# A change to a kernel

A Trainium2 kernel in raw Bass. Each change is traced through the code before it is run; then its result is given, and at the end why.

## The inputs

From the reference program:

~~~python
D_MODEL = 1024
BATCH = 1
SEQ = 1024
DEPTH = 1
CHUNK = 64
D_MLSTM = D_MODEL // 2
D_POOL = D_MODEL - D_MLSTM
N_HEADS = 4
HEAD_DIM = D_MLSTM // N_HEADS
CONV_WIDTH = 4
POOL_WINDOWS = (2, 4, 8, 16)
N_POOL_GROUPS = len(POOL_WINDOWS)
POOL_GROUP_DIM = D_POOL // N_POOL_GROUPS
N_EXPERT_GROUPS = 4
EXPERTS_PER_GROUP = 8
N_EXPERTS = N_EXPERT_GROUPS * EXPERTS_PER_GROUP
TOP_K = 2
D_EXPERT = D_MODEL // 2
MOE_BLOCK = 128
EPS = 1e-6
COL_U = 0
COL_V = COL_U + D_MLSTM
COL_O = COL_V + D_MLSTM
COL_I = COL_O + D_MLSTM
COL_F = COL_I + N_HEADS
COL_P = COL_F + N_HEADS
IN_COLS = COL_P + D_POOL
N_MIXERS = 3
N_HEADS_2 = 16
HEAD_DIM_2 = D_MODEL // N_HEADS_2
Q_BLOCK = 128
SG_CHUNK = 128
SG_WIDTH = D_MODEL
SG_GROUPS = 8
SG_GROUP_DIM = SG_WIDTH // SG_GROUPS
CONV_WIDTH_2 = 31
D_FF = 4 * D_MODEL
N_A = (DEPTH + 2) // N_MIXERS
N_B = (DEPTH + 1) // N_MIXERS
N_C = DEPTH // N_MIXERS
_drawn_inputs = setup_inputs
def setup_inputs(seed=0):
    out = dict(first_inputs(seed))
    for name, value in second_inputs(seed + 1).items():
        if name != "x":
            out[name + "_2"] = value
    return out
def setup_inputs(seed=0):
    import zlib
    import numpy as np
    out = dict(_drawn_inputs(seed))
    spreads = {}
    factors = {'b_igate': 200.0,
     'mlstm_norm_g': 3.845,
     'b_pool': 3.77,
     'b_router_group': 4.393,
     'b_router_expert': 4.141,
     'final_g': 2.733,
     'norm_mix_2': 7.982,
     'fox_q_norm_2': 8.0,
     'fox_k_norm_2': 8.0,
     'norm_mlp_2': 8.0}
    for name, (base, spread) in spreads.items():
        noise = np.random.default_rng([zlib.crc32(name.encode()), seed]).standard_normal(out[name].shape)
        drawn = base * np.exp(spread * noise) if base else spread * noise
        out[name] = jnp.asarray(drawn.astype(out[name].dtype))
    for name, factor in factors.items():
        out[name] = (out[name] * factor).astype(out[name].dtype)
    return out
~~~

## The kernel

This version passes the check below. Parts that the changes do not touch are left out, as marked.

~~~python
from contextlib import ExitStack
import concourse.bass as bass
from concourse import mybir
F32 = mybir.dt.float32
F32R = mybir.dt.float32r
I32 = mybir.dt.int32
U32 = mybir.dt.uint32
BF16 = mybir.dt.bfloat16
ALU = mybir.AluOpType
ACT = mybir.ActivationFunctionType
X = mybir.AxisListType.X
P = 128
S = 1024
D = 1024
TT = S // P
KT = D // P
# ... lines 17 to 28 left out
DE = 512
JT = DE // P
MINB = S * 2 // P
MAXB = S * 2 // P + NE
HF = 16
# ... lines 34 to 37 left out
LATE = 6 * D + 2 * P
def build(nc, a, out):
    top = ExitStack()
    with top:
        def sbuf(ctx, name, shape, dt=F32):
            return ctx.enter_context(nc.sbuf_tensor(name, shape, dt))
        sems = []
        def phase(f, *more, free=True):
            def sem(name):
                sems.append(nc.alloc_semaphore(name))
                return sems[-1]
            f(nc, a, sbuf, sem, psum, bank, ident, ones, mhalf, mods, *more)
            if free:
                nc.clear_and_free_semaphores(sems)
                nc.all_engine_barrier()
                sems.clear()
        psum = top.enter_context(nc.psum_tensor("psum", [P, 8, HALF], F32))
        bank = [psum[:, i, :] for i in range(8)]
        ident = sbuf(top, "ident", [P, P])
        ones = sbuf(top, "ones", [P, P])
        mhalf = sbuf(top, "minus_half", [P, 1])
        mods = nc.dram_tensor("modulation_rows", [12, D], F32, kind="Internal").ap()
        normed_dram = nc.dram_tensor("normed_rows", [S, D], F32, kind="Internal").ap()
        moe_dram = nc.dram_tensor("expert_rows", [MAXB * P, D], F32, kind="Internal").ap()
        f_dram = nc.dram_tensor("log_forget_sums", [HF, S], F32, kind="Internal").ap()
        heads_dram = nc.dram_tensor("heads_outputs", [D, S], F32, kind="Internal").ap()
        rows_dram = (nc.dram_tensor("decay_rows", [TT, HM * P], F32, kind="Internal").ap(),
                     nc.dram_tensor("inter_rows", [TT, HM * P], F32, kind="Internal").ap(),
                     nc.dram_tensor("state_decays", [1, TT * HM], F32, kind="Internal").ap())
        x1_dram = nc.dram_tensor("first_residual", [S, D], F32, kind="Internal").ap()
        x2_dram = nc.dram_tensor("second_residual", [S, D], F32, kind="Internal").ap()
        x3_dram = nc.dram_tensor("third_residual", [S, D], F32, kind="Internal").ap()
        parts = nc.dram_tensor("hidden_parts", [7, FF // (4 * P), P, 2, HALF], F32, kind="Internal").ap()
        stored = nc.alloc_semaphore("heads_stored")
        gated = nc.alloc_semaphore("w_out_gated")
        arena = (nc.sbuf_base + 31) // 32 * 32
        def place(name, kb, shape, dt=F32):
            return nc.alloc_sbuf_tensor_at(name, shape, dt, offset=arena + int(kb * 1024))
        grow = place("fox_gate_row", 34, [P, D])
        o_ahead = [place(f"fox_out_o_{k}", kb, [P, D]) for k, kb in enumerate((70, 78, 38, 46, 54, 62, 86))]
        w_ahead = [place(f"fox_w_out_{k}", kb, [P, D]) for k, kb in enumerate((74, 82, 42, 50, 58, 66))]
        with ExitStack() as xs:
            chosen = (sbuf(xs, "group_logits", [P, TT, 8]), sbuf(xs, "group_max", [P, TT, 8]), sbuf(xs, "expert_max", [P, TT, 8]),
                      sbuf(xs, "expert_onehot", [P, 2, TT, NE], BF16), sbuf(xs, "membership", [P, TT, NE], BF16), sbuf(xs, "iota_32", [P, NE]))
            late_at = (nc.sbuf_base + 31) // 32 * 32
            picks = nc.alloc_sbuf_tensor_at("shift_picks", [32 + KT, D], F32R, offset=late_at + 12 * D)
            first_raw = [place(f"first_w_{m}", 34.5 + 16 * n, [P, KT * DE]) for n, m in enumerate(("gate", "up", "down"))]
            first_in = [nc.alloc_semaphore(f"first_{m}_loaded") for m in ("gate", "up", "down")]
            masks = [nc.alloc_sbuf_tensor_at(f"{n}_bf16", [P, P], BF16, offset=late_at + 24 * D + 4 * P + 2 * P * i) for i, n in enumerate(("ones", "preceding"))]
            phase(mixer, x1_dram, normed_dram, moe_dram, rows_dram, chosen, picks, first_raw, first_in, masks)
            late = sbuf(xs, "late_rows", [P, LATE])
            shift_parts = nc.alloc_sbuf_tensor_at("shift_parts", [32 + KT, P], F32R, offset=late_at + 24 * D + 4 * P)
            rows_i = sbuf(xs, "slot_rows", [P, 2, TT], I32)
            gate2 = sbuf(xs, "token_gates", [P, TT, 2])
# ... lines 92 to 99 stand in the diff
    w_in_pk = w_in.rearrange("(p k) n -> p k n", k=KT)
    DM = HM * P
    decay_dram, inter_dram, aprev_dram = rows_dram
    gl8, gm8, em8, oh, mem, io = chosen
    with ExitStack() as ctx:
# ... lines 105 to 119 left out
        stat = sbuf(ctx, "x_stat", [P, TT, 2])
# ... lines 121 to 144 left out
        xr = sgo
        hrow, gain, shift = ucT[:, 0:2, :], ucT[:, 2, :], zrow[0:1, 1, :]
        ones_at = sbuf(ctx, "shift_selector", [1, 32 + 2 * KT])
        shift_parts = sbuf(ctx, "mix_shift_parts", [32 + KT, P], F32R)
# ... lines 149 to 163 left out
        s_sq, s_e, s_rs, s_sc, s_tr, s_hh, s_hl = [sem("y_" + n) for n in
# ... lines 165 to 185 left out
        grow = wb[:, 1].rearrange("p k t -> p (k t)")
# ... lines 187 to 226 left out
        with nc.Block() as block:
# ... lines 228 to 917 left out
            def _(pe):
# ... lines 919 to 1064 left out
                for i in range(TT + 3):
# ... lines 1066 to 1142 left out
                    if i == 0:
                        pe.wait_ge(p_ev, 2 * HM)
                        keep_busy(pe, bank[7], ident, 6)
                    if i == 1:
                        keep_busy(pe, bank[7], ident, 3)
                    if i < TT:
                        pe.wait_ge(c_hn, i + 1)
# ... lines 1150 to 1156 stand in the diff
        bexp = sbuf(ctx, "block_expert", [1, MAXB], I32)
        npair = sbuf(ctx, "block_pairs", [1, 1], I32)
        WE = KT * DE
        raw_space = sbuf(ctx, "w_raw_space", [P, 3 * WE + 64])
        raw = dict(zip(("gate", "up", "down"), first_raw))
# ... lines 1162 to 1165 left out
        def load(sp, kind, e):
            sp.dma_start(raw[kind][:], dram[kind][bass.ds(e, 1)].rearrange("o p n -> (o p) n")).then_inc(ld[kind], 16)
        with ExitStack() as c2:
# ... lines 1169 to 1206 left out
            tob = sbuf(c2, "block_tokens", [P, 2, TT, MAXB], F32R)
            turned = psum[:, 0:2, :].rearrange("p b n -> p (b n)")
            s_ix, s_tr, s_hh, s_hl = [sem("b_" + n) for n in ("index", "turned", "h_high", "h_low")]
            s_wh, s_wl, s_us = [sem("b_" + n) for n in ("w_high", "w_low", "w_used")]
            s_sg, s_gg, s_gt, s_gh, s_gl, s_ob = [sem("b_" + n) for n in ("silu", "gated", "gatedT", "g_high", "g_low", "out_copied")]
# ... lines 1212 to 1216 left out
            grow = late[:, 0:D]
# ... lines 1218 to 1225 stand in the diff
            def gate_at(n):
# ... lines 1227 to 1251 left out
            with nc.Block() as block:
                @block.sync
                def _(sp):
# ... lines 1255 to 1279 left out
                    def loads(n, u, left):
                        if left >= 1:
# ... lines 1282 to 1286 left out
                            else:
                                sp.wait_ge(s_wl, gate_at(n + 1) * 2 + 2)
                                sp.sem_inc(s_own2, 1)
                                sp.dma_start(raw["gate"][:], dram["down"][bass.ds(e1, 1)].rearrange("o p n -> (o p) n")).then_inc(ld["gate"], 16)
# ... lines 1291 to 1296 stand in the diff
                    sp.wait_ge(t_cz, 5)
                    for r in (0, 32):
# ... lines 1299 to 1304 stand in the diff
                    pool.iota(part[:], [[0, 1]], base=0, channel_multiplier=P, allow_small_or_imprecise_dtypes=True).then_inc(t_c, 1)
                    pool.iota(iblk[:], [[P, MAXB]], base=0, channel_multiplier=0, allow_small_or_imprecise_dtypes=True).then_inc(t_c, 1)
                    pool.iota(tok[:], [[P, TT]], base=0, channel_multiplier=1, allow_small_or_imprecise_dtypes=True).then_inc(t_c, 1)
                    pool.iota(ipos[:], [[1, P]], base=0, channel_multiplier=0, allow_small_or_imprecise_dtypes=True).then_inc(t_c, 1)
                    pool.iota(iop[:], [[2 * P, MAXB // 2]], base=0, channel_multiplier=0, allow_small_or_imprecise_dtypes=True).then_inc(t_c, 1)
                    pool.memset(slots[:, MAXB:MAXB + 1], 0).then_inc(t_c, 1)
                    pool.wait_ge(t_oh, 1)
                    pool.tensor_tensor(tob[:, 0], ohb[:, 0], over(tok[:], MAXB), ALU.mult).then_inc(t_tob, 1)
                    pool.wait_ge(t_sl, 1)
                    for m in range(3):
                        if m == 2:
                            pool.wait_ge(t_np, 1)
                            pool.wait_ge(s_tr, 1)
                        pool.indirect_dma_start(xg[:, m % 2, :], None, normed_dram,
                                                bass.IndirectOffsetOnAxis(ap=slots[:, m:m + 1], axis=0)).then_inc(s_x[m % 2], 16)
                    def gather(n, u, left):
                        if left >= 2:
                            v = 1 - u
                            pool.wait_ge(s_tr, n + 2)
                            pool.tensor_copy(idx[:, v:v + 1], slots[:, bass.ds(n + 3, 1)]).then_inc(s_ix, 1)
                            pool.wait_ge(s_ix, n + 1)
                            pool.sem_inc(s_own, 1)
                            pool.indirect_dma_start(xg[:, v, :], None, normed_dram,
                                                    bass.IndirectOffsetOnAxis(ap=idx[:, v:v + 1], axis=0)).then_inc(s_x[v], 16)
# ... lines 1329 to 1492 left out
                def _(dve):
# ... lines 1494 to 1497 left out
                    def gated(m, s):
# ... lines 1499 to 1558 left out
                    def step(n, u, left):
# ... lines 1560 to 1567 left out
                        if left >= 1:
                            gated(n + 1, up_at(n + 1))
# ... lines 1570 to 1573 left out
                        if left == 0:
# ... lines 1575 to 1577 left out
                            dve.tensor_tensor(ob[:, u, :], psum[:, 5:7, :].rearrange("p b n -> p (b n)"), grow, ALU.mult).then_inc(s_ob, 1)
                    over_blocks(dve, step)
def keep_busy(pe, out, ident, n):
    for _ in range(n):
        ins = pe.matmul(out.rearrange("p (j t) -> p j t", t=P), ident[:], ident[:].unsqueeze(1).to_broadcast([P, HALF // P, P]), start=True, stop=True)
    return ins
def split_mm(pe, out, stationary, moving, start, stop):
    (sh, sl), (mh, ml) = stationary, moving
# ... lines 1586 to 1592 stand in the diff
        hTh = sbuf(outer, "fox_hT_high", [P, KT, S], F32R)
        hTl = sbuf(outer, "fox_hT_low", [P, KT, S], F32R)
        with ExitStack() as c2:
# ... lines 1596 to 1606 left out
            stat = sbuf(c2, "join_stat", [P, TT, 4])
# ... lines 1608 to 1615 left out
            F = late[:, 0:2 * S].rearrange("p (h s) -> p h s", h=2)
            pe_ = late[:, 2 * S:2 * S + 11 * P]
            po_ = late[:, 2 * S + 11 * P:2 * S + 26 * P]
            o = late[:, 2 * S + 26 * P:3 * S + 26 * P]
# ... lines 1620 to 1631 stand in the diff
            pTh = sbuf(c2, "probsT_high", [P, 2, HALF], F32R)
            pTl = sbuf(c2, "probsT_low", [P, 2, HALF], F32R)
# ... lines 1634 to 1646 stand in the diff
            s_la = sem("v_last")
            turned = [psum[:, b:b + 2, :].rearrange("p b (k t) -> p (b k) t", t=P) for b in (0, 2)]
# ... lines 1649 to 1683 left out
            with nc.Block() as block:
                @block.sync
                def _(sp):
# ... lines 1687 to 1692 left out
                    def forget(i, h):
# ... lines 1694 to 1703 stand in the diff
                        sp.dma_start(f_dram[:, at], fr[:, 1, :]).then_inc(s_fst, 16)
# ... lines 1705 to 1718 stand in the diff
                    for r in range(2):
# ... lines 1720 to 1737 stand in the diff
                    store(7)
                    weights(4)
                    for i in range(PAIRS):
# ... lines 1741 to 1746 left out
                        if i == PAIRS - 1:
                            sp.wait_ge(s_pj, 2 * NT)
                            sp.dma_start(grow[:], mods[6 + GATE_A:7 + GATE_A, :].to_broadcast([P, D])).then_inc(s_wa, 16)
                            for k in range(6):
                                sp.dma_start(w_ahead[k][:], w_out[k * P:(k + 1) * P, :]).then_inc(s_wa, 16)
                            sp.wait_ge(s_st, 16 * (PAIRS - 1))
                            for k in range(7):
                                sp.dma_start(o_ahead[k][:], o_dram[k * P:(k + 1) * P, :]).then_inc(s_ah, 16)
                        sp.wait_ge(s_o, 8 * i + 8)
                        sp.dma_start(o_dram[i * P:(i + 1) * P, :], o[:]).then_inc(s_st, 16)
                    sp.wait_ge(s_ah, 112)
# ... lines 1758 to 1768 stand in the diff
                        pool.tensor_scalar(stat[:, t, 0:1], stat[:, t, 0:1], 1.0, EPS, ALU.mult, ALU.add).then_inc(s_v1, 1)
                        pool.wait_ge(s_v1, 2 * t + 2)
                        pool.tensor_tensor(stat[:, t, 1:2], stat[:, t, 1:2], stat[:, t, 2:3], ALU.add).then_inc(s_v2, 1)
                        pool.wait_ge(s_v2, t + 1)
                        pool.tensor_tensor(stat[:, t, 2:4], stat[:, t, 0:2], mhalf[:].to_broadcast([P, 2]), ALU.pow).then_inc(s_rt, 1)
                    def root(m):
                        if not 0 <= m < NB:
                            return
                        pool.wait_ge(s_ss, m + 1)
                        pool.tensor_scalar(ss[:, m % 2, :], ss[:, m % 2, :], 1.0 / DH, EPS, ALU.mult, ALU.add).then_inc(s_e, 1)
# ... lines 1779 to 1808 stand in the diff
                    root(4)
                    root(5)
                    root(6)
                    root(7)
                    root(8)
                    for n in range(3 * QUADS, NG + QUADS, QUADS):
                        root(n // 2 + 3)
                        root(n // 2 + 4)
                @block.tensor
                def _(pe):
                    def turn_rows(t):
                        if t == 0:
                            pe.wait_ge(s_cl, 1)
                        if t >= 2:
                            pe.wait_ge(s_hl, t - 1)
                        for hf in range(2):
# ... lines 1825 to 1831 stand in the diff
                        if c >= 1:
# ... lines 1833 to 1916 left out
                    def turn_batch(m):
                        if not 0 <= m < NB:
                            return
                        z = z_batch[m]
                        if z >= 2:
                            pe.wait_ge(s_hi, z - 1)
                            pe.wait_ge(s_lo, z - 1)
                        pe.wait_ge(s_qn, m + 1)
                        for x in range(2):
                            for u in range(2):
# ... lines 1927 to 1954 stand in the diff
                    logits(0, 0)
# ... lines 1956 to 1961 left out
                    turn_batch(3)
# ... lines 1963 to 2095 left out
                def _(act):
                    def high_weights(m):
                        i, c = divmod(m, 2)
                        if m >= 1:
                            act.wait_ge(s_w, 48 * m)
                        if i >= 1:
                            act.wait_ge(s_pj, 2 * (TT * i - 1) + c + 1)
                        act.activation(wh[:, 4 * c:4 * c + 4, 0:W3], w[:], ACT.Copy).then_inc(s_wh, 1)
                    def exp(n, u):
# ... lines 2105 to 2108 left out
                        act.activation(probs(n, u), probs(n, u), ACT.Exp, scale=-1.0, bias=mn[:, j % 4:j % 4 + 1],
                                       accum_out=rs[:, j % 4:j % 4 + 1]).then_inc(s_ex, 1)
                    def high_probs(n, b):
                        if not 0 <= n < NG:
                            return
                        z, y = z_block[n, b], y_block[n, b]
# ... lines 2115 to 2121 stand in the diff
                    def copy_out(n):
                        if not 0 <= n < NG:
# ... lines 2124 to 2126 left out
                        if g == 0 and h == 0 and i >= 1:
                            act.wait_ge(s_st, 16 * i)
                        half = (n % 2) * 2 * P
                        act.activation(o[rows[h], 2 * g * P:2 * (g + 1) * P], bank[7][rows[1 - h], half:half + 2 * P], ACT.Copy).then_inc(s_oc, 1)
                    def rows_out(q):
                        if not 0 <= q < NT:
# ... lines 2133 to 2138 stand in the diff
                            act.activation(lz[:, t, :], bank[4][:, W3:W3 + HF], ACT.Copy).then_inc(s_lz, 1)
                        act.activation(qk[:, q % 4, :], bank[4][:, 0:2 * P], ACT.Copy).then_inc(s_raw, 1)
                        act.activation(va[:, i % 2, t, :].rearrange("p (a d) -> p a d", d=DH)[:, 0:4:3, :],
                                       bank[4][:, 2 * P:W3].rearrange("p (h d) -> p h d", d=DH), ACT.Copy).then_inc(s_vh, 1)
                    def square(m):
# ... lines 2144 to 2148 left out
                        act.activation(sq[:], qk[:, 2 * (m % 2):2 * (m % 2) + 2, :], ACT.Square).then_inc(s_sq, 1)
                    def high_batch(m):
                        if not 0 <= m < NB:
                            return
                        i, c = divmod(m, 4)
                        z = z_batch[m]
                        at = slice(2 * c * P, 2 * (c + 1) * P)
                        src = bank[5 + z % 2]
# ... lines 2157 to 2162 stand in the diff
                            ins = act.activation(kh[i % 2][rows[1 - h], h, at], src[rows[h], 2 * P:HALF], ACT.Copy, scale=gq[rows[h], 1:2])
                        ins.then_inc(s_hi, 1)
# ... lines 2165 to 2171 stand in the diff
                    def square_joined(t):
# ... lines 2173 to 2183 stand in the diff
                    def forget_ln(c):
                        act.wait_ge(s_fe, c + 1)
                        act.activation(fr[:, 1, :], fr[:, 1, :], ACT.Ln, bias=1.0).then_inc(s_fl, 1)
                    def high_forget():
                        act.wait_ge(s_wf, 32)
                        for m in range(2):
                            ins = act.activation(wh[:, 4 * m:4 * m + 4, W3:W3 + HF], wf[:, 4 * m:4 * m + 4, :], ACT.Copy)
                        ins.then_inc(s_wfh, 1)
                    act.wait_ge(s_ct, 1)
                    act.activation(shift_parts[:], bank[6][0:32 + KT, 0:P], ACT.Copy).then_inc(s_ch, 1)
                    high_weights(0)
                    square_joined(0)
# ... lines 2196 to 2237 stand in the diff
                    forget_exp(0)
                    forget_ln(0)
                    rows_out(6)
                    high_batch(1)
                    high_weights(2)
                    rows_out(7)
                    square(3)
                    high_batch(2)
# ... lines 2246 to 2248 left out
                    high_weights(3)
# ... lines 2250 to 2252 left out
                    rows_out(8)
                    high_probs(0, 0)
                    high_batch(3)
# ... lines 2256 to 2333 left out
                    for n in range(3 * QUADS, NG + QUADS, QUADS):
# ... lines 2335 to 2368 left out
                        high_batch(n // 2 + 4)
                @block.vector
                def _(dve):
# ... lines 2372 to 2375 left out
                    def forgotten(n, u):
# ... lines 2377 to 2383 left out
                        if u == 0 and g == 2 and i == 0:
# ... lines 2385 to 2390 stand in the diff
                                                 1.0, -NEG, ALU.add, ALU.min, mn[:, j % 4:j % 4 + 1]).then_inc(s_add, 1)
# ... lines 2392 to 2418 left out
                    def v_low(q):
                        if not 0 <= q < NT:
                            return
                        i, t = divmod(q, TT)
                        dve.wait_ge(s_vh, q + 1)
                        v = va[:, i % 2, t, :].rearrange("p (a d) -> p a d", d=DH)
                        dve.tensor_tensor(v[:, 1:3, :], bank[4][:, 2 * P:W3].rearrange("p (h d) -> p h d", d=DH), v[:, 0:4:3, :].bitcast(F32), ALU.subtract).then_inc(s_vl, 1)
                    def sums(m):
                        if not 0 <= m < NB:
                            return
                        dve.wait_ge(s_sq, m + 1)
                        if m >= 2:
                            dve.wait_ge(s_qn, m - 1)
                        dve.tensor_reduce(ss[:, m % 2, :], sq[:].rearrange("p t (x d) -> p (t x) d", d=DH), X, ALU.add).then_inc(s_ss, 1)
# ... lines 2433 to 2438 left out
                    def low_batch(m):
                        if not 0 <= m < NB:
                            return
                        i, c = divmod(m, 4)
                        z = z_batch[m]
                        at = slice(2 * c * P, 2 * (c + 1) * P)
                        src = bank[5 + z % 2]
                        dve.wait_ge(s_hi, z + 1)
                        if m == 0:
                            dve.wait_ge(s_c, 1)
                        if m == 4:
                            dve.wait_ge(s_kz, 1)
                        for h in range(2):
                            dve.scalar_tensor_tensor(qs[i % 2][rows[1 - h], h, at], src[rows[h], 0:2 * P], gq[rows[h], 2:3],
                                                     qs[i % 2][rows[h], h, at].bitcast(F32), ALU.mult, ALU.subtract)
                            ins = dve.scalar_tensor_tensor(kl[i % 2][rows[h], h, at], src[rows[h], 2 * P:HALF], gq[rows[h], 1:2],
# ... lines 2455 to 2479 stand in the diff
                            dve.wait_ge(s_fst, 16 * c)
# ... lines 2481 to 2501 left out
                    def gated(k):
                        dve.wait_ge(s_wa, 112)
                        dve.tensor_tensor(w_ahead[k][:], w_ahead[k][:], grow[:], ALU.mult).then_inc(s_wg, 1)
                    dve.wait_ge(s_ch, 1)
                    dve.tensor_tensor(shift_parts[32:32 + KT, :], bank[6][32:32 + KT, 0:P], shift_parts[32:32 + KT, :].bitcast(F32), ALU.subtract).then_inc(s_cl, 1)
                    low_weights(0)
                    first_result(0)
                    second_result(0)
                    final_scaled(0)
                    first_result(1)
                    second_result(1)
# ... lines 2513 to 2565 stand in the diff
                    v_low(6)
                    forget_sums(0)
                    normed(2)
                    low_batch(1)
                    low_weights(2)
                    sums(3)
# ... lines 2572 to 2579 left out
                    v_low(7)
# ... lines 2581 to 2793 left out
    scale = place("n_scale", 62, [P, D])
    xr = [place(f"x3_rows{i}", kb, [P, D]) for i, kb in enumerate((70, 74, 78, 58))]
    gain = place("n_gain", 82, [P, D])
    shift = place("n_shift", 86, [P, D])
    junk = place("n_square", 34, [P, D])
    stat = place("n_stat", 206, [P, TT, 2])
# ... lines 2800 to 2852 left out
    slots = [0, 1, 3, 4, 5, 6, 7, 8, 2, 9]
# ... lines 2854 to 2874 left out
        before = [b for b in range(c) if bank_of(b) == bank_of(c)]
        return before[-1] if before else None
    def unit_before(i):
        before = [b for b in range(i) if unit_bank[b] == unit_bank[i]]
# ... lines 2879 to 2882 left out
        at = slice(t * P, (t + 1) * P)
# ... lines 2884 to 3521 left out
            def scaled_rows(t):
                dve.wait_ge(n_rs, t + 1)
                if t == 5:
                    dve.wait_ge(s_xst[3], 16)
                    dve.wait_ge(n_sc, 4)
                if t >= 6:
                    dve.wait_ge(n_tr, unit_of["t3", t - 6] + 1)
                    dve.wait_ge(n_t, 4 * (t - 6) + 3)
                dve.scalar_tensor_tensor(rows_of(t)[:], xr[x_of(t)][:], stat[:, t, 1:2], gain[:], ALU.mult, ALU.mult).then_inc(n_sc, 1)
                dve.wait_ge(n_sc, t + 1)
                dve.tensor_tensor(rows_of(t)[:], rows_of(t)[:], shift[:], ALU.add).then_inc(n_sh, 1)
# ... lines 3533 to 3818 left out
~~~

## The check

Each version is built for the chip and then run in the instruction-level simulator with its race detector on. The run must end, and the outputs must be finite and agree with the reference within bounds. A version can fail by a data race, a semaphore race, a deadlock, NaN or inf, wrong values, a read of memory that it has not written, or a refusal by the build. The simulator fills memory that was never written with NaN and refuses most reads of bytes that still belong to an earlier tile.

## Change 1, to the kernel above

~~~diff
--- before.py
+++ after.py
@@ -92,8 +92,9 @@
             w_qkv = sbuf(xs, "w_qkv", [P, KT // 2, 3 * P])
             idb = sbuf(xs, "ident_bf16", [P, P], BF16)
             cm = sbuf(xs, "causal_bf16", [P, P], BF16)
-            phase(moe, x1_dram, normed_dram, moe_dram, late, rows_i, gate2, w_qkv, idb, cm, picks, chosen, first_raw, first_in, masks)
-            phase(attention, x1_dram, moe_dram, x2_dram, f_dram, heads_dram, late, rows_i, gate2, w_qkv, idb, cm, stored, gated, grow, o_ahead, w_ahead, picks, shift_parts, free=False)
+            x_rest = nc.alloc_sbuf_tensor_at("first_residual_rows", [P, TT - 2, D], F32, offset=204288)
+            phase(moe, x1_dram, normed_dram, moe_dram, late, rows_i, gate2, w_qkv, idb, cm, picks, chosen, first_raw, first_in, masks, x_rest)
+            phase(attention, x1_dram, moe_dram, x2_dram, f_dram, heads_dram, late, rows_i, gate2, w_qkv, idb, cm, stored, gated, grow, o_ahead, w_ahead, picks, shift_parts, x_rest, free=False)
         phase(fox_out_mlp, place, x2_dram, heads_dram, x3_dram, parts, stored, gated, grow, o_ahead, w_ahead, out)
 def mixer(nc, a, sbuf, sem, psum, bank, ident, ones, mhalf, mods, x1_dram, normed_dram, moe_dram, rows_dram, chosen, picks, first_raw, first_in, masks):
     w_in = a["w_in"][0]
@@ -1150,7 +1151,7 @@
                         for h in range(HM):
                             ins = pe.transpose(bank[2][:, h * P:(h + 1) * P], hn[:, h * P:(h + 1) * P], ident[:])
                         ins.then_inc(c_h, 1)
-def moe(nc, a, sbuf, sem, psum, bank, ident, ones, mhalf, mods, x1_dram, normed_dram, moe_dram, late, rows_i, gate2, w_qkv, idb, cm, picks, chosen, first_raw, first_in, masks):
+def moe(nc, a, sbuf, sem, psum, bank, ident, ones, mhalf, mods, x1_dram, normed_dram, moe_dram, late, rows_i, gate2, w_qkv, idb, cm, picks, chosen, first_raw, first_in, masks, x_rest):
     gl8, gm8, em8, oh, mem, io = chosen
     with ExitStack() as ctx:
         slots = sbuf(ctx, "slots", [P, MAXB + 1], I32)
@@ -1218,8 +1219,8 @@
             w_pk = a["fox_w_in_2"][0].rearrange("(p k) n -> p k n", k=KT)
             s_x = [sem("b_gather0"), sem("b_gather1")]
             s_out = [sem("b_store0"), sem("b_store1")]
-            t_c, t_rk, t_ch, t_bt, t_be, t_np, t_row, t_oh, t_sl, t_st, t_go, t_ex, t_x1, t_tob = [sem("t_" + n) for n in
-                ("consts", "ranks", "chain", "experts_turned", "block_experts", "pairs", "rows", "onehots", "slots", "slots_ready", "gate_in", "exps", "residual", "block_tokens")]
+            t_c, t_rk, t_ch, t_bt, t_be, t_np, t_row, t_oh, t_sl, t_st, t_go, t_ex, t_x1, t_tob, t_xr = [sem("t_" + n) for n in
+                ("consts", "ranks", "chain", "experts_turned", "block_experts", "pairs", "rows", "onehots", "slots", "slots_ready", "gate_in", "exps", "residual", "block_tokens", "x_rest")]
             HW_ = WE // 2
             def over(x, n):
                 return x.unsqueeze(len(x.shape)).to_broadcast([*x.shape, n])
@@ -1291,6 +1292,8 @@
                     over_blocks(sp, loads)
                     for g in range(3):
                         sp.dma_start(w_qkv[:, :, g * P:(g + 1) * P], w_pk[:, 0:4, g * D:g * D + P]).then_inc(t_wq, 16)
+                    for t in range(2, TT):
+                        sp.dma_start(x_rest[:, t - 2, :], x1_dram[t * P:(t + 1) * P, :]).then_inc(t_xr, 16)
                     sp.wait_ge(t_fg, 2)
                     for t in range(2):
                         sp.dma_start(late[:, (4 + t) * D:(5 + t) * D], x1_dram[t * P:(t + 1) * P, :]).then_inc(t_x1, 16)
@@ -1299,6 +1302,7 @@
                         sp.dma_start(late[:, 6 * D + r:6 * D + r + KT], mods[6 + SHIFT_A:7 + SHIFT_A, :].rearrange("o (p k) -> (o p) k", k=KT)).then_inc(t_x1, 16)
                     sp.wait_ge(t_wq, 48)
                     sp.wait_ge(t_x1, 64)
+                    sp.wait_ge(t_xr, 16 * (TT - 2))
                 @block.gpsimd
                 def _(pool):
                     pool.memset(onerow[:], 1.0).then_inc(t_c, 1)
@@ -1586,7 +1590,7 @@
     pe.matmul(out, sh, mh, start=start, stop=False)
     pe.matmul(out, sh, ml, start=False, stop=False)
     return pe.matmul(out, sl, mh, start=False, stop=stop)
-def attention(nc, a, sbuf, sem, psum, bank, ident, ones, mhalf, mods, x1_dram, moe_dram, x2_dram, f_dram, o_dram, late, rows_i, gate2, w, idb, cm, s_st, s_wg, grow, o_ahead, w_ahead, picks, shift_parts):
+def attention(nc, a, sbuf, sem, psum, bank, ident, ones, mhalf, mods, x1_dram, moe_dram, x2_dram, f_dram, o_dram, late, rows_i, gate2, w, idb, cm, s_st, s_wg, grow, o_ahead, w_ahead, picks, shift_parts, x_rest):
     w_pk = a["fox_w_in_2"][0].rearrange("(p k) n -> p k n", k=KT)
     w_out = a["fox_w_out_2"][0]
     with ExitStack() as outer:
@@ -1620,12 +1624,9 @@
             gq = sbuf(c2, "qk_gain", [P, 3])
             mn = sbuf(c2, "row_min", [P, 4])
             rs = sbuf(c2, "row_sum", [P, 4])
-            with ExitStack() as early:
-                r0 = sbuf(early, "result0", [P, 2, D])
-                r1 = sbuf(early, "result1", [P, 2, D])
-                zr = sbuf(early, "final_rows", [P, 2, D])
-                x3rd = sbuf(early, "third_rows", [P, D])
-                junk = sbuf(early, "squares", [P, D])
+            results = [nc.alloc_sbuf_tensor_at(f"result{u}", [P, 2, D], F32, offset=at) for u, at in enumerate((196096, 181600, 157024))]
+            z_first = nc.alloc_sbuf_tensor_at("final_rows", [P, 2, D], F32, offset=148832)
+            junk = nc.alloc_sbuf_tensor_at("squares", [P, D], F32, offset=165216)
             qs.append(sbuf(c2, "q_stacked_odd", [P, 2, S], F32R))
             kh.append(sbuf(c2, "k_high_twice_odd", [P, 2, S], F32R))
             kl.append(sbuf(c2, "k_low_odd", [P, 2, S], F32R))
@@ -1634,13 +1635,13 @@
             rows = (slice(0, DH), slice(DH, P))
             final, fgain = [late[:, n * D:(n + 1) * D] for n in range(1, 3)]
             shift_cols = late[:, 6 * D:6 * D + 32 + KT]
-            xr = (late[:, 4 * D:5 * D], late[:, 5 * D:6 * D], x3rd[:])
+            xr = [late[:, (4 + t) * D:(5 + t) * D] if t < 2 else x_rest[:, t - 2, :] for t in range(TT)]
+            zr = [z_first[:, 0, :], z_first[:, 1, :], late[:, 0:D], *xr[0:TT - 3]]
             s_mg, s_x2, s_z, s_sq1, s_sq2, s_v1, s_v2, s_rt = [sem("j_" + n) for n in
                 ("first_result", "second_residual", "final_scaled", "square", "squares", "eps", "second_eps", "rstd")]
             s_xn, s_tr, s_hh, s_hl, s_xo, s_kz = [sem("j_" + n) for n in ("normed", "turned", "high", "low", "out", "zeroed")]
             s_ct, s_ch, s_cl = sem("j_shift_turned"), sem("j_shift_high"), sem("j_shift_low")
-            s_g = [[sem(f"j_gather{k}{u}") for u in range(2)] for k in range(2)]
-            s_x1 = [sem(f"j_x1_{u}") for u in range(3)]
+            s_g = [[sem(f"j_gather{k}{u}") for u in range(3)] for k in range(2)]
             s_xs = [sem("j_store0"), sem("j_store1")]
             s_wf, s_wfh, s_wfl, s_lz, s_ft, s_fx, s_fa, s_fe, s_fl, s_fm, s_fs, s_fst = [sem("v_" + n) for n in
                 ("wforget", "high", "low", "logits", "turned", "rows", "abs", "exp", "ln", "log_forget", "sums", "stored")]
@@ -1694,10 +1695,6 @@
                         if i >= 1:
                             sp.wait_ge(s_add, 16 * (i - 1) + 8 * h + 8)
                         sp.dma_start(F[:, h, :], f_dram[2 * i + h:2 * i + h + 1, :].to_broadcast([P, S])).then_inc(s_f[h], 16)
-                    def residual(t):
-                        if t >= 3:
-                            sp.wait_ge(s_tr, t - 2)
-                        sp.dma_start(xr[t % 3], x1_dram[t * P:(t + 1) * P, :]).then_inc(s_x1[t % 3], 16)
                     def forget_half(c):
                         at = slice(c * HALF, (c + 1) * HALF)
                         sp.wait_ge(s_fs, c + 1)
@@ -1705,14 +1702,14 @@
                         sp.wait_ge(s_fst, 16 * c + 16)
                         if c == 0:
                             sp.wait_ge(s_z, TT)
+                            sp.wait_ge(s_xs[0], 32)
                         for h in range(2):
                             sp.dma_start(F[:, h, at], f_dram[h:h + 1, at].to_broadcast([P, HALF])).then_inc(s_f[h], 16)
                     def store(t):
                         sp.wait_ge(s_xo, t + 1)
-                        sp.dma_start(x2_dram[t * P:(t + 1) * P, :], zr[:, t % 2, :]).then_inc(s_xs[t % 2], 16)
+                        sp.dma_start(x2_dram[t * P:(t + 1) * P, :], zr[t]).then_inc(s_xs[t % 2], 16)
                     for k in range(2):
                         sp.wait_ge(s_g[k][0], 16)
-                    residual(2)
                     weights(1)
                     sp.dma_start(wf[:], w_pk[:, :, 3 * D:3 * D + HF]).then_inc(s_wf, 16)
                     sp.dma_start(fb[:], a["fox_b_f_2"][0].rearrange("(h o) -> h o", o=1)).then_inc(s_wf, 16)
@@ -1720,18 +1717,10 @@
                         for n, name in enumerate(("fox_q_norm_2", "fox_k_norm_2")):
                             sp.dma_start(gq[rows[r], n:n + 1], a[name][0].rearrange("(d o) -> d o", o=1)).then_inc(s_gain, 16)
                     store(0)
-                    residual(3)
                     store(1)
                     weights(2)
-                    residual(4)
-                    residual(5)
-                    store(2)
-                    store(3)
-                    residual(6)
-                    store(4)
-                    residual(7)
-                    store(5)
-                    store(6)
+                    for t in range(2, TT - 1):
+                        store(t)
                     forget_half(0)
                     weights(3)
                     forget_half(1)
@@ -1758,11 +1747,11 @@
                 @block.gpsimd
                 def _(pool):
                     def gather(t):
-                        if t >= 2:
-                            pool.wait_ge(s_x2, t - 1)
-                        for k, r in enumerate((r0, r1)):
-                            pool.indirect_dma_start(r[:, t % 2, :], None, moe_dram,
-                                                    bass.IndirectOffsetOnAxis(ap=rows_i[:, k, t:t + 1], axis=0)).then_inc(s_g[k][t % 2], 16)
+                        if t >= 3:
+                            pool.wait_ge(s_x2, t - 2)
+                        for k in range(2):
+                            pool.indirect_dma_start(results[t % 3][:, k, :], None, moe_dram,
+                                                    bass.IndirectOffsetOnAxis(ap=rows_i[:, k, t:t + 1], axis=0)).then_inc(s_g[k][t % 3], 16)
                     def rstd(t):
                         pool.wait_ge(s_sq2, t + 1)
                         pool.tensor_scalar(stat[:, t, 2:3], stat[:, t, 0:1], EPS, EPS * EPS, ALU.mult, ALU.add).then_inc(s_v1, 1)
@@ -1779,30 +1768,32 @@
                         pool.wait_ge(s_e, m + 1)
                         pool.tensor_tensor(ss[:, m % 2, :], ss[:, m % 2, :], mhalf[:].to_broadcast([P, 8]), ALU.pow).then_inc(s_rq, 1)
                     def clear_even():
+                        pool.wait_ge(s_sq2, TT)
                         pool.memset(kl[0][:].bitcast(F32), 0.0).then_inc(s_c, 1)
                     def clear_odd():
                         for u in range(2):
                             pool.wait_ge(s_xs[u], 16 * (TT // 2))
+                        pool.wait_ge(s_tr, 6)
                         pool.memset(kl[1][:].bitcast(F32), 0.0).then_inc(s_kz, 1)
                     gather(0)
                     gather(1)
                     gather(2)
+                    gather(3)
                     rstd(0)
+                    gather(4)
                     rstd(1)
-                    gather(3)
-                    gather(4)
+                    gather(5)
                     rstd(2)
+                    gather(6)
                     rstd(3)
-                    gather(5)
-                    clear_even()
-                    gather(6)
+                    gather(7)
                     rstd(4)
                     root(0)
                     rstd(5)
-                    gather(7)
                     rstd(6)
+                    clear_even()
+                    root(1)
                     rstd(7)
-                    root(1)
                     root(2)
                     root(3)
                     clear_odd()
@@ -1825,7 +1816,7 @@
                             pe.matmul(bank[2 * (t % 2) + hf], shift_parts[:], picks[:, hf * HALF:(hf + 1) * HALF], start=True, stop=False)
                         pe.wait_ge(s_xn, t + 1)
                         for k in range(KT):
-                            ins = pe.matmul(turned[t % 2][:, k, :], xr[t % 3][:, k:D:KT], ident[:], start=False, stop=k % 4 == 3, is_transpose=True)
+                            ins = pe.matmul(turned[t % 2][:, k, :], xr[t][:, k:D:KT], ident[:], start=False, stop=k % 4 == 3, is_transpose=True)
                         ins.then_inc(s_tr, 1)
                     def turn_forget(c):
                         pe.wait_ge(s_lz, 4 * c + 4)
@@ -1927,28 +1918,26 @@
                                 ins = pe.transpose(bank[5 + z % 2][:, (2 * x + u) * P:(2 * x + u + 1) * P], qk[:, 2 * (m % 2) + u, x * P:(x + 1) * P], ident[:])
                         ins.then_inc(s_t, 1)
                     pe.transpose(bank[6][0:32 + KT, 0:P], shift_cols, ident[:]).then_inc(s_ct, 1)
-                    keep_busy(pe, bank[7], ident, 14)
+                    keep_busy(pe, bank[7], ident, 15)
                     turn_rows(0)
-                    keep_busy(pe, bank[7], ident, 4)
+                    keep_busy(pe, bank[7], ident, 5)
+                    turn_rows(1)
+                    keep_busy(pe, bank[7], ident, 1)
                     project(0, range(0, 8))
-                    keep_busy(pe, bank[7], ident, 1)
-                    turn_rows(1)
                     turn_rows(2)
-                    keep_busy(pe, bank[7], ident, 1)
                     project(1, range(0, 8))
                     turn_rows(3)
-                    keep_busy(pe, bank[7], ident, 2)
                     project(2, range(0, 8))
-                    turn_batch(0)
                     turn_rows(4)
                     project(3, range(0, 8))
+                    turn_batch(0)
                     turn_rows(5)
                     project(4, range(0, 8))
                     turn_forget(0)
                     turn_rows(6)
                     project(5, range(0, 8))
+                    turn_batch(1)
                     turn_rows(7)
-                    turn_batch(1)
                     project(6, range(0, 8))
                     project(7, range(0, 8))
                     turn_batch(2)
@@ -2115,7 +2104,7 @@
                         width = HALF if b < n % QUADS else 3 * P
                         act.wait_ge(s_t, z + 1)
                         if y == 0:
-                            act.wait_ge(s_sq2, TT)
+                            act.wait_ge(s_tr, TT)
                         if y >= 2:
                             act.wait_ge(s_pv, y - 1)
                         act.activation(pTh[:, y % 2, 0:width], bank[5 + z % 2][:, 0:width], ACT.Copy).then_inc(s_hi, 1)
@@ -2133,6 +2122,8 @@
                             return
                         i, t = divmod(q, TT)
                         act.wait_ge(s_pj, 2 * q + 2)
+                        if q == TT:
+                            act.wait_ge(s_x2, TT)
                         if q >= 4:
                             act.wait_ge(s_t, z_batch[q // 2 - 2] + 1)
                         if i == 0:
@@ -2157,6 +2148,12 @@
                         act.wait_ge(s_t, z + 1)
                         if m == 0:
                             act.wait_ge(s_gn, 1)
+                            act.wait_ge(s_x2, 6)
+                            for u in range(2):
+                                act.wait_ge(s_xs[u], 16)
+                        if m == 4:
+                            act.wait_ge(s_xs[0], 64)
+                            act.wait_ge(s_xs[1], 48)
                         for h in range(2):
                             act.activation(qs[i % 2][rows[h], h, at], src[rows[h], 0:2 * P], ACT.Copy, scale=gq[rows[h], 2:3])
                             act.activation(kh[i % 2][rows[h], h, at], src[rows[h], 2 * P:HALF], ACT.Copy, scale=gq[rows[h], 1:2])
@@ -2165,7 +2162,7 @@
                     def out_rows(t):
                         act.wait_ge(s_rt, t + 1)
                         act.wait_ge(s_xn, t + 1)
-                        act.activation(zr[:, t % 2, :], zr[:, t % 2, :], ACT.Copy, scale=stat[:, t, 2:3]).then_inc(s_xo, 1)
+                        act.activation(zr[t], zr[t], ACT.Copy, scale=stat[:, t, 2:3]).then_inc(s_xo, 1)
                     def high_rows(t):
                         act.wait_ge(s_tr, t + 1)
                         act.activation(hTh[:, :, t * P:(t + 1) * P], turned[t % 2], ACT.Copy).then_inc(s_hh, 1)
@@ -2173,11 +2170,11 @@
                         act.wait_ge(s_x2, t + 1)
                         if t >= 1:
                             act.wait_ge(s_sq2, t)
-                        act.activation(junk[:], xr[t % 3], ACT.Square, scale=D ** -0.5, accum_out=stat[:, t, 0:1]).then_inc(s_sq1, 1)
+                        act.activation(junk[:], xr[t], ACT.Square, scale=D ** -0.5, accum_out=stat[:, t, 0:1]).then_inc(s_sq1, 1)
                     def square_final(t):
                         act.wait_ge(s_z, t + 1)
                         act.wait_ge(s_sq1, t + 1)
-                        act.activation(junk[:], zr[:, t % 2, :], ACT.Square, scale=D ** -0.5, accum_out=stat[:, t, 1:2]).then_inc(s_sq2, 1)
+                        act.activation(junk[:], zr[t], ACT.Square, scale=D ** -0.5, accum_out=stat[:, t, 1:2]).then_inc(s_sq2, 1)
                     def forget_exp(c):
                         act.wait_ge(s_fa, c + 1)
                         act.activation(fr[:, 1, :], fr[:, 1, :], ACT.Exp, scale=-1.0).then_inc(s_fe, 1)
@@ -2196,42 +2193,42 @@
                     square_final(0)
                     square_joined(1)
                     square_final(1)
+                    high_weights(1)
+                    high_forget()
                     out_rows(0)
                     high_rows(0)
-                    high_weights(1)
-                    out_rows(1)
-                    high_forget()
                     square_joined(2)
                     square_final(2)
+                    out_rows(1)
+                    high_rows(1)
                     square_joined(3)
+                    rows_out(0)
                     square_final(3)
-                    rows_out(0)
-                    high_rows(1)
                     out_rows(2)
-                    out_rows(3)
                     high_rows(2)
                     square_joined(4)
                     rows_out(1)
                     square_final(4)
                     square(0)
+                    out_rows(3)
+                    high_rows(3)
                     square_joined(5)
+                    rows_out(2)
                     square_final(5)
-                    rows_out(2)
-                    high_rows(3)
                     out_rows(4)
-                    out_rows(5)
                     high_rows(4)
                     square_joined(6)
+                    rows_out(3)
                     square_final(6)
-                    rows_out(3)
                     square(1)
+                    out_rows(5)
                     high_rows(5)
                     square_joined(7)
+                    rows_out(4)
+                    square_final(7)
+                    high_batch(0)
                     out_rows(6)
-                    square_final(7)
-                    rows_out(4)
                     high_rows(6)
-                    high_batch(0)
                     rows_out(5)
                     square(2)
                     high_rows(7)
@@ -2385,6 +2382,9 @@
                             dve.wait_ge(s_f[h], 32)
                         if n >= 2 and u == 0:
                             dve.wait_ge(s_t, z_block[n - 2, (n - 2) % QUADS] + 1)
+                        if j == 2:
+                            dve.wait_ge(s_xs[0], 48)
+                            dve.wait_ge(s_xs[1], 32)
                         dve.wait_ge(s_lg, j + 1)
                         b = 2 * (j % 2)
                         dve.tensor_tensor_reduce(probs(n, u), psum[:, b:b + 2, :].rearrange("p b n -> p (b n)")[:, 0:width], F[:, h, 0:width],
@@ -2455,25 +2455,23 @@
                                                            kh[i % 2][rows[h], h, at].bitcast(F32), ALU.mult, ALU.subtract)
                         ins.then_inc(s_lo, 1)
                     def first_result(t):
-                        dve.wait_ge(s_g[0][t % 2], 16 * (t // 2) + 16)
-                        if t >= 2:
-                            dve.wait_ge(s_x1[t % 3], 16 * ((t + 1) // 3))
-                        dve.scalar_tensor_tensor(xr[t % 3], r0[:, t % 2, :], gate2[:, t, 0:1], xr[t % 3], ALU.mult, ALU.add).then_inc(s_mg, 1)
+                        dve.wait_ge(s_g[0][t % 3], 16 * (t // 3) + 16)
+                        dve.scalar_tensor_tensor(xr[t], results[t % 3][:, 0, :], gate2[:, t, 0:1], xr[t], ALU.mult, ALU.add).then_inc(s_mg, 1)
                     def second_result(t):
-                        dve.wait_ge(s_g[1][t % 2], 16 * (t // 2) + 16)
+                        dve.wait_ge(s_g[1][t % 3], 16 * (t // 3) + 16)
                         dve.wait_ge(s_mg, t + 1)
-                        dve.scalar_tensor_tensor(xr[t % 3], r1[:, t % 2, :], gate2[:, t, 1:2], xr[t % 3], ALU.mult, ALU.add).then_inc(s_x2, 1)
+                        dve.scalar_tensor_tensor(xr[t], results[t % 3][:, 1, :], gate2[:, t, 1:2], xr[t], ALU.mult, ALU.add).then_inc(s_x2, 1)
                     def final_scaled(t):
-                        if t >= 2:
-                            dve.wait_ge(s_xs[t % 2], 16 * (t // 2))
+                        if t >= 3:
+                            dve.wait_ge(s_tr, t - 2)
                         dve.wait_ge(s_x2, t + 1)
-                        dve.tensor_tensor(zr[:, t % 2, :], xr[t % 3], final, ALU.mult).then_inc(s_z, 1)
+                        dve.tensor_tensor(zr[t], xr[t], final, ALU.mult).then_inc(s_z, 1)
                     def low_rows(t):
                         dve.wait_ge(s_hh, t + 1)
                         dve.tensor_tensor(hTl[:, :, t * P:(t + 1) * P], turned[t % 2], hTh[:, :, t * P:(t + 1) * P].bitcast(F32), ALU.subtract).then_inc(s_hl, 1)
                     def scaled_rows(t):
                         dve.wait_ge(s_rt, t + 1)
-                        dve.scalar_tensor_tensor(xr[t % 3], zr[:, t % 2, :], stat[:, t, 3:4], fgain, ALU.mult, ALU.mult).then_inc(s_xn, 1)
+                        dve.scalar_tensor_tensor(xr[t], zr[t], stat[:, t, 3:4], fgain, ALU.mult, ALU.mult).then_inc(s_xn, 1)
                     def forget_rows(c):
                         dve.wait_ge(s_ft, c + 1)
                         if c >= 1:
@@ -2513,53 +2511,53 @@
                     final_scaled(1)
                     scaled_rows(0)
                     first_result(2)
+                    second_result(2)
+                    final_scaled(2)
                     scaled_rows(1)
                     low_rows(0)
-                    second_result(2)
                     low_weights(1)
                     low_forget()
-                    final_scaled(2)
                     first_result(3)
                     second_result(3)
                     final_scaled(3)
                     scaled_rows(2)
-                    scaled_rows(3)
                     low_rows(1)
                     v_low(0)
                     query_gain()
                     first_result(4)
                     second_result(4)
                     final_scaled(4)
-                    first_result(5)
+                    scaled_rows(3)
                     low_rows(2)
                     v_low(1)
+                    sums(0)
+                    first_result(5)
                     second_result(5)
-                    sums(0)
                     final_scaled(5)
                     scaled_rows(4)
+                    low_rows(3)
+                    v_low(2)
                     normed(0)
                     first_result(6)
-                    scaled_rows(5)
-                    v_low(2)
-                    low_rows(3)
                     second_result(6)
                     final_scaled(6)
-                    first_result(7)
+                    scaled_rows(5)
                     low_rows(4)
                     v_low(3)
+                    first_result(7)
                     second_result(7)
+                    final_scaled(7)
                     scaled_rows(6)
-                    final_scaled(7)
                     low_rows(5)
                     v_low(4)
                     sums(1)
                     forget_rows(0)
                     scaled_rows(7)
                     low_rows(6)
+                    low_batch(0)
+                    v_low(5)
                     normed(1)
-                    v_low(5)
                     forget_abs(0)
-                    low_batch(0)
                     sums(2)
                     low_rows(7)
                     forget_min(0)
~~~

### Trace

1. Diff, in order.
 - build: adds `x_rest`, [P, 6, D] fp32 at byte 204288, passed to moe and attention.
 - moe: new semaphore `t_xr`, six loads from `x1_dram`, one final wait.
 - attention buffers: the `early` stack becomes fixed addresses: three `results` slots, `z_first`, `junk`. `xr` becomes eight rows (two in `late`, six in `x_rest`). `zr` becomes `z_first` (two rows), `late[:, 0:D]`, then `xr[0..4]`. `s_g` gains a third slot; `s_x1` goes.
 - sync: `residual` goes; `forget_half(0)` gains `s_xs[0]` ≥ 32; stores read `zr[t]`.
 - gpsimd: gathers over three slots, new waits in `clear_even` and `clear_odd`, new order.
 - tensor: `turn_rows(1)` moves before `project(0)`, batches move.
 - scalar: waits in `high_probs`, `rows_out`, `high_batch`; new order.
 - vector: waits at `j == 2`; `final_scaled` loses its `s_xs` wait and gains one on `s_tr`; new order.

2. Do the fixed addresses fit? `x_rest` takes 6 x 4096 = 24576 bytes, ending at 228864, against 224 KiB = 229376. `results` occupy 196096–204288, 181600–189792 and 157024–165216; `z_first` 148832–157024; `junk` 165216–169312. None overlap one another. The old tail, three 8192-byte odd buffers plus `pTh` and `pTl` at 4096 each, is 32768 bytes. If that tail starts at 196096 it too ends at 228864, agreeing with the new addresses. The exact base is left out, but no overflow is visible.

3. What lies over the new buffers? Under that layout the odd query rows cover `results[0]`, odd high keys cover `xr[2]` and `xr[3]` (that is `zr[5]`, `zr[6]`), odd low keys cover `xr[4]` and `xr[5]`, and `pTh` and `pTl` cover `xr[6]` and `xr[7]`. The added waits match: `high_batch(4)` asks for stores 0, 2, 4, 6 and 1, 3, 5; `clear_odd` asks for all stores and `s_tr` ≥ 6; the first high probability asks `s_tr` ≥ 8. At the even side, `high_batch(0)` asks for `s_x2` ≥ 6 and stores 0 and 1. The intended regions are covered; whether the waits prove what they intend is a separate question, taken in step 7.

4. Who writes `xr[2..7]` before `first_result(2)`? moe issues `sp.dma_start(x_rest[:, t - 2, :], x1_dram[...])` six times and ends with `t_xr` ≥ 96, the total. The phase then runs `nc.all_engine_barrier()`. So the removed `s_x1` waits have a substitute. Whether any moe buffer is still live at 204288 when those loads start lies in lines left out.

5. Gather slots. Slot t % 3: gather 3 waits `s_x2` ≥ 1, gather 7 waits `s_x2` ≥ 5. The vector side waits 16 * (t // 3) + 16: 16 for t = 0, 32 for t = 4, 48 for t = 7. `second_result` of the previous user ran after both gathers of that slot landed, so each slot's semaphore has one gather in flight. This closes by `pool.wait_ge(s_x2, t - 2)`.

6. Row reuse and deadlock.
 - `final_scaled(3)` writes `xr[0]` after `s_tr` ≥ 1; `turn_rows(0)` needs `scaled_rows(0)`, earlier on the vector queue. `final_scaled(5)` needs `turn_rows(2)`, which needs `scaled_rows(2)` and `low_rows(0)`, both earlier. `final_scaled(7)` needs `s_tr` ≥ 5, with `scaled_rows(4)` and `low_rows(2)` earlier.
 - `clear_even` waits `s_sq2` ≥ 8; `square_final(7)` follows `rows_out(4)`, which needs `project(4)` and `low_rows(4)`, before `final_scaled(7)`. `scaled_rows(7)` then follows through `rstd(7)`, with `root(1)` served by `sums(1)`, earlier.
 - `high_batch(0)` needs stores 0 and 1, issued from `s_xo` early. `turn_batch(1)` needs `normed(1)`, which needs `root(1)`. No cycle appears.

7. Removed waits around the stores. The old `final_scaled(t)` had `dve.wait_ge(s_xs[t % 2], 16 * (t // 2))`: before row 2 was produced, store 0 had fully landed, so each of the two store semaphores had at most one DMA in flight. The new line is `dve.wait_ge(s_tr, t - 2)`, which says nothing about stores. `store(t)` now waits only `s_xo` ≥ t + 1. Can store 2 start before store 0 lands? `s_xo` 3 comes from `out_rows(2)`, which needs `s_rt` and `s_xn`; neither depends on `s_xs`. `zr[2]` is a different buffer. Nothing else holds it, so yes; the same goes for store 4.

8. Which waits ask for an intermediate value of these semaphores?
 - Scalar, `high_batch(0)`: `act.wait_ge(s_xs[u], 16)`. On that queue `out_rows(2)`, `out_rows(4)` and `out_rows(5)` come before it, so stores 0, 2 and 4 on `s_xs[0]`, and stores 1, 3 and 5 on `s_xs[1]`, may all be outstanding.
 - Sync, `forget_half(0)`: `sp.wait_ge(s_xs[0], 32)`, after stores 0, 2, 4 and 6 were issued.
 - Vector, `j == 2`: `s_xs[0]` ≥ 48 and `s_xs[1]` ≥ 32, with store 6 and store 5 able to contribute.

 The Trainium skill's DMA page says that each of a DMA's engines adds its own +1, that completion is not FIFO per issuing engine, and that two DMAs in flight on one semaphore let a threshold pass before the earlier one has landed. So `s_xs[0]` ≥ 16 can be met by part of store 0 plus part of store 2.

9. Does another wait close it? The sync queue issues stores in order, but issue order is not completion order. The first wait covering all stores is `clear_odd`, `16 * (TT // 2)` = 64 on each, on gpsimd and later than `high_batch(0)`. No printed wait separates store 0 from store 2. The memory consequence follows: `high_batch(0)` may write the even query rows over `z_first` while store 0 still reads it.

10. Remaining places. `forget_half(0)` overwrites half of `late[:, 0:D]`, which is `zr[2]`, and half of `final`; `s_z` ≥ 8 closes the latter, while the former rests on the wait for 32. `turn_batch(0)` after `project(3)` still precedes `rows_out(4)`, which waits for it, so the four `qk` slots hold. The kept order of `turn_batch(0)`, `turn_forget(0)`, `turn_batch(1)` leaves the bank sequence as it was.

11. Weighing. Addresses, gathers and instruction order hold as far as printed. The fault is the loss of the wait that kept one store per semaphore, while new waits of 16, 32 and 48 were added on those shared semaphores. The first met is the scalar wait for 16 in `high_batch(0)`, which different stores' increments can meet. A semaphore race is forecast, with a data race on `z_first` as its consequence. A pass remains possible if the detector treats stores of one queue as completing in order.

Verdict before the run: it fails with a semaphore race (chance of passing: 27 in 100).

### Result

The version failed with a semaphore race.

~~~text
SemaphoreRace: Activation (I-11347) waits for semaphore $128 j_store0 >= 16, which can be met by SP (I-6072) (incremented it to 16) and also by SP (I-6084) (incremented it to 48): on hardware the wait may pass after either.
~~~

## Trying a fix

Steps 7 to 9 found it: the message's `j_store0` >= 16 is `high_batch(0)`'s wait, with store 0 (to 16) and store 4 (to 48) unordered. Ordering each store behind its semaphore's previous one, inside `store`, mends the waits for 16 without more semaphores.

~~~diff
--- before.py
+++ after.py
@@ -1707,4 +1707,6 @@
                             sp.dma_start(F[:, h, at], f_dram[h:h + 1, at].to_broadcast([P, HALF])).then_inc(s_f[h], 16)
                     def store(t):
+                        if t >= 2:
+                            sp.wait_ge(s_xs[t % 2], 16 * (t // 2))
                         sp.wait_ge(s_xo, t + 1)
                         sp.dma_start(x2_dram[t * P:(t + 1) * P, :], zr[t]).then_inc(s_xs[t % 2], 16)
~~~

Store t now starts only after stores t - 2 and earlier on its semaphore have landed, so its increments are ordered after those that waits for 16, 32 and 48 count. The sync queue waits only for its own issued stores, so no cycle is added, and the totals stay 64. The remaining risk is a hidden data race, such as early writes to `o` over `zr[4]`, whose order rests partly on left-out lines. Chance of passing: 83 in 100.

The patched version passed the check.

The pass confirms that ordering the stores within each semaphore removes the race; the patched version was not run on a chip. The patch cures the fault: every partial wait on `s_xs` now counts completed predecessors. It gives up the overlap of stores of equal parity, and work behind them on the sync queue is held too, but keeps the change's buffers. The risk over `zr[4]` rested partly on left-out lines, as the try said.

## Why change 1 failed

For a wait for at least a count, a further increment that could also help to meet it is safe only when it is ordered after the wait or after the increments counted. Before the change, `dve.wait_ge(s_xs[t % 2], 16 * (t // 2))` in `final_scaled(t)` gave that order. The change removed it, so the increments of store 4 are ordered neither after the wait for 16 nor after those of store 0. The Trainium skill's DMA page says engines finish independently. By it, writes of `high_batch(0)` on a chip might land on `z_first` while store 0 reads it, if the left-out addresses overlap.

The trace in hindsight. Steps 7 and 8 decided it.

Step 8's list of intermediate waits is incomplete: `act.wait_ge(s_xs[1], 48)` in `high_batch(4)` is also below the total of 64. The wait added to `store(t)` covers this one too.

Steps 2 and 3 rest on an assumed base for the overlay, and the data race of step 9 rests on left-out addresses of the even query rows. The failure settles that in-order issue of stores does not protect the wait; the patched version's pass supports the layout, in the simulator only.

To carry over. When DMA stores move from a reused buffer to separate buffers, check whether the removed reuse wait was also what kept one DMA in flight per shared semaphore, before trusting any wait for less than the total.
